# Zero-filling the extra expert items' rows of `item_rows` from a scratch area in the shared "plain" region during the layer-0 feed-forward

A Trainium2 kernel in raw Bass, reviewed for correctness before it was run.

## The reference

~~~python
import jax, jax.numpy as jnp
from jax import lax
import numpy as np
D_MODEL = 1024
BATCH = 1
SEQ = 256
DEPTH = 2
DEC_BATCH = 8
DEC_SEQ = 8
PAST_LEN = 2048
PAGE_SIZE = 128
MIX_WIDTH = D_MODEL
SGU_HEADS = 4
SGU_WIDTH = MIX_WIDTH // 2
SGU_HEAD_DIM = SGU_WIDTH // SGU_HEADS
CHUNK = 128
POOL_WINDOWS = (2, 4, 8, 16)
POOL_GROUPS = len(POOL_WINDOWS)
POOL_WIDTH = MIX_WIDTH - SGU_WIDTH
POOL_GROUP_DIM = POOL_WIDTH // POOL_GROUPS
POOL_BUF = max(POOL_WINDOWS) - 1
IN_WIDTH = 2 * SGU_WIDTH + POOL_WIDTH
D_FF = 7 * D_MODEL // 2
N_EXPERTS = 8
TOP_K = 2
N_DENSE = (DEPTH + 1) // 2
N_MOE = DEPTH // 2
EPS = 1e-6
kernel_name = 'hybrid_sgu_pool_adaln_decoder_step'
def rmsnorm(x, g):
    xf = x.astype(jnp.float32)
    xf = xf * lax.rsqrt(jnp.mean(xf * xf, axis=-1, keepdims=True) + EPS)
    return xf.astype(x.dtype) * g
def head_layernorm(v, g, b):
    B, L, _ = v.shape
    vf = v.astype(jnp.float32).reshape(B, L, SGU_HEADS, SGU_HEAD_DIM)
    mu = jnp.mean(vf, axis=-1, keepdims=True)
    var = jnp.mean(jnp.square(vf - mu), axis=-1, keepdims=True)
    vn = ((vf - mu) * lax.rsqrt(var + EPS)).reshape(B, L, SGU_WIDTH)
    return vn.astype(v.dtype) * g + b
def adaln_params(c, w, b):
    mod = jax.nn.silu(c) @ w + b
    return jnp.split(mod[:, None, :], 6, axis=-1)
def modulate(x, g, shift, scale):
    return rmsnorm(x, g) * (1 + scale) + shift
def chunk_sgu(u, v_raw, g, b, sgu_w, sgu_b, chunk):
    B, L, _ = v_raw.shape
    v = head_layernorm(v_raw, g, b)
    vc = v.reshape(B, L // chunk, chunk, SGU_HEADS, SGU_HEAD_DIM)
    mask = jnp.tril(jnp.ones((chunk, chunk), dtype=bool))
    w = jnp.where(mask[None], sgu_w[:, :chunk, :chunk], 0).astype(v.dtype)
    bias = sgu_b[:, :chunk].T[None, None, :, :, None]
    mixed = jnp.einsum('hts,bnshd->bnthd', w, vc) + bias
    y = u * mixed.reshape(B, L, SGU_WIDTH)
    return y, v
def pool_mix(buf, p, pos, pool_w, pool_scale):
    B, L, _ = p.shape
    xpad = jnp.concatenate([buf.astype(p.dtype), p], axis=1)
    cs = jnp.cumsum(xpad.astype(jnp.float32), axis=1)
    cs = jnp.concatenate([jnp.zeros((B, 1, POOL_WIDTH), jnp.float32), cs], axis=1)
    pf = p.astype(jnp.float32)
    outs = []
    for gi, win in enumerate(POOL_WINDOWS):
        lo, hi = gi * POOL_GROUP_DIM, (gi + 1) * POOL_GROUP_DIM
        wsum = cs[:, POOL_BUF + 1:, lo:hi] - cs[:, POOL_BUF + 1 - win:POOL_BUF + 1 - win + L, lo:hi]
        cnt = jnp.minimum(win, pos + 1).astype(jnp.float32)[None, :, None]
        outs.append(wsum / cnt - pf[:, :, lo:hi])
    d = jnp.concatenate(outs, axis=-1).astype(p.dtype).reshape(B, L, POOL_GROUPS, POOL_GROUP_DIM)
    y = jnp.einsum('blgc,gcd->blgd', d, pool_w).reshape(B, L, POOL_WIDTH) * pool_scale
    return y, xpad[:, -POOL_BUF:]
def swiglu(h, w1, w3, w2):
    return (jax.nn.silu(h @ w1) * (h @ w3)) @ w2
def moe_swiglu(h, router_w, w1, w3, w2):
    B, L, D = h.shape
    t = h.reshape(B * L, D)
    logits = (t @ router_w).astype(jnp.float32)
    top_v, top_i = lax.top_k(logits, TOP_K)
    gates = jax.nn.softmax(top_v, axis=-1)
    out = jnp.zeros((B * L, D), jnp.float32)
    for e in range(N_EXPERTS):
        w_e = jnp.sum(jnp.where(top_i == e, gates, 0.0), axis=-1)
        out = out + w_e[:, None] * swiglu(t, w1[e], w3[e], w2[e]).astype(jnp.float32)
    return out.astype(h.dtype).reshape(B, L, D)
def setup_inputs(seed: int = 0) -> dict:
    key = jax.random.key(seed)
    ks = jax.random.split(key, 32)
    f32 = jnp.float32
    nrm = lambda k, shape, s: jax.random.normal(k, shape, f32) * s
    gain = lambda k, shape: 1.0 + nrm(k, shape, 0.02)
    return {
        'x_prompt': nrm(ks[0], (BATCH, SEQ, D_MODEL), 1.0),
        'x_sample': nrm(ks[1], (DEC_BATCH, DEC_SEQ, D_MODEL), 1.0),
        'state_pool': nrm(ks[2], (DEPTH, DEC_BATCH, POOL_BUF, POOL_WIDTH), 1.0),
        'c_prompt': nrm(ks[3], (BATCH, D_MODEL), 1.0),
        'c_sample': nrm(ks[4], (DEC_BATCH, D_MODEL), 1.0),
        'norm1_g': gain(ks[5], (DEPTH, D_MODEL)),
        'norm2_g': gain(ks[6], (DEPTH, D_MODEL)),
        'ada_w': nrm(ks[7], (DEPTH, D_MODEL, 6 * D_MODEL), 0.5 * D_MODEL ** -0.5),
        'ada_b': nrm(ks[8], (DEPTH, 6 * D_MODEL), 0.02),
        'w_in': nrm(ks[9], (DEPTH, D_MODEL, IN_WIDTH), D_MODEL ** -0.5),
        'v_norm_g': gain(ks[10], (DEPTH, SGU_WIDTH)),
        'v_norm_b': nrm(ks[11], (DEPTH, SGU_WIDTH), 0.02),
        'sgu_w': nrm(ks[12], (DEPTH, SGU_HEADS, CHUNK, CHUNK), CHUNK ** -0.5),
        'sgu_b': 1.0 + nrm(ks[13], (DEPTH, SGU_HEADS, CHUNK), 0.1),
        'pool_w': nrm(ks[14], (DEPTH, POOL_GROUPS, POOL_GROUP_DIM, POOL_GROUP_DIM), POOL_GROUP_DIM ** -0.5),
        'pool_scale': 1.0 + nrm(ks[15], (DEPTH, POOL_WIDTH), 0.1),
        'branch_a_g': gain(ks[16], (DEPTH, SGU_WIDTH)),
        'branch_b_g': gain(ks[17], (DEPTH, POOL_WIDTH)),
        'w_out': nrm(ks[18], (DEPTH, MIX_WIDTH, D_MODEL), MIX_WIDTH ** -0.5),
        'ffn_w1': nrm(ks[19], (N_DENSE, D_MODEL, D_FF), D_MODEL ** -0.5),
        'ffn_w3': nrm(ks[20], (N_DENSE, D_MODEL, D_FF), D_MODEL ** -0.5),
        'ffn_w2': nrm(ks[21], (N_DENSE, D_FF, D_MODEL), D_FF ** -0.5),
        'router_w': nrm(ks[22], (N_MOE, D_MODEL, N_EXPERTS), D_MODEL ** -0.5),
        'moe_w1': nrm(ks[23], (N_MOE, N_EXPERTS, D_MODEL, D_FF), D_MODEL ** -0.5),
        'moe_w3': nrm(ks[24], (N_MOE, N_EXPERTS, D_MODEL, D_FF), D_MODEL ** -0.5),
        'moe_w2': nrm(ks[25], (N_MOE, N_EXPERTS, D_FF, D_MODEL), D_FF ** -0.5),
        'final_g': gain(ks[26], (D_MODEL,)),
    }
def reference(x_prompt, x_sample, state_pool, c_prompt, c_sample, norm1_g, norm2_g, ada_w, ada_b,
              w_in, v_norm_g, v_norm_b, sgu_w, sgu_b, pool_w, pool_scale, branch_a_g, branch_b_g,
              w_out, ffn_w1, ffn_w3, ffn_w2, router_w, moe_w1, moe_w3, moe_w2, final_g):
    pos_p = jnp.arange(x_prompt.shape[1], dtype=jnp.int32)
    pos_s = PAST_LEN + jnp.arange(x_sample.shape[1], dtype=jnp.int32)
    buf_p0 = jnp.zeros((x_prompt.shape[0], POOL_BUF, POOL_WIDTH), x_prompt.dtype)
    def run_layer(l, x, c, buf, pos, chunk):
        sh1, sc1, gt1, sh2, sc2, gt2 = adaln_params(c, ada_w[l], ada_b[l])
        h = modulate(x, norm1_g[l], sh1, sc1)
        z = h @ w_in[l]
        u = jax.nn.gelu(z[..., :SGU_WIDTH])
        v_raw = jax.nn.gelu(z[..., SGU_WIDTH:2 * SGU_WIDTH])
        p = z[..., 2 * SGU_WIDTH:]
        ya, v = chunk_sgu(u, v_raw, v_norm_g[l], v_norm_b[l], sgu_w[l], sgu_b[l], chunk)
        yb, new_buf = pool_mix(buf, p, pos, pool_w[l], pool_scale[l])
        mix = jnp.concatenate([rmsnorm(ya, branch_a_g[l]), rmsnorm(yb, branch_b_g[l])], axis=-1) @ w_out[l]
        x = x + gt1 * mix
        h = modulate(x, norm2_g[l], sh2, sc2)
        if l % 2 == 0:
            f = swiglu(h, ffn_w1[l // 2], ffn_w3[l // 2], ffn_w2[l // 2])
        else:
            f = moe_swiglu(h, router_w[l // 2], moe_w1[l // 2], moe_w3[l // 2], moe_w2[l // 2])
        x = x + gt2 * f
        return x, new_buf, v
    xp, xs = x_prompt, x_sample
    bufs_p, bufs_s, vs_p, vs_s = [], [], [], []
    for l in range(DEPTH):
        xp, bp, vp = run_layer(l, xp, c_prompt, buf_p0, pos_p, CHUNK)
        xs, bs, vsm = run_layer(l, xs, c_sample, state_pool[l], pos_s, x_sample.shape[1])
        bufs_p.append(bp)
        bufs_s.append(bs)
        vs_p.append(vp[:, -CHUNK:])
        vs_s.append(vsm)
    y_prompt = rmsnorm(xp, final_g)
    y_sample = rmsnorm(xs, final_g)
    pool_state_prompt = jnp.stack(bufs_p, axis=0)
    pool_state_sample = jnp.stack(bufs_s, axis=0)
    chunk_v_prompt = jnp.stack(vs_p, axis=0)
    chunk_v_sample = jnp.stack(vs_s, axis=0)
    return (y_prompt, y_sample, pool_state_prompt, pool_state_sample, chunk_v_prompt, chunk_v_sample)
_drawn_inputs = setup_inputs
def setup_inputs(seed=0):
    import zlib
    import numpy as np
    out = dict(_drawn_inputs(seed))
    spreads = {}
    factors = {'norm2_g': 3.449,
     'v_norm_g': 2.907,
     'v_norm_b': 2.82,
     'branch_a_g': 6.145,
     'branch_b_g': 6.316,
     'final_g': 2.777}
    for name, (base, spread) in spreads.items():
        noise = np.random.default_rng([zlib.crc32(name.encode()), seed]).standard_normal(out[name].shape)
        drawn = base * np.exp(spread * noise) if base else spread * noise
        out[name] = __import__('jax').numpy.asarray(drawn.astype(out[name].dtype))
    for name, factor in factors.items():
        out[name] = (out[name] * factor).astype(out[name].dtype)
    return out
~~~

## The kernel before

This version passed the check below.

Parts that the change does not touch are left out, as marked.

~~~python
from contextlib import ExitStack
import numpy as np
import concourse.bass as bass
import concourse.mybir as mybir
F32 = mybir.dt.float32
F32R = mybir.dt.float32r
I32 = mybir.dt.int32
U32 = mybir.dt.uint32
ALU = mybir.AluOpType
ACT = mybir.ActivationFunctionType
AX = mybir.AxisListType
P = 128
D = 1024
KD = D // P
DEPTH = 2
NP_TOK = 256
NSEQ = 8
TS = 8
NS_TOK = NSEQ * TS
T = NP_TOK + NS_TOK
VBLK = (0, P, T - P)
BLK = [P, P, NS_TOK]
NBLK = len(BLK)
ROWS = 1 + NSEQ
NMOD = 6 * KD
QROWS = 32
H = 4
HALF = 512
BUF = 15
WIN = (2, 4, 8, 16)
BIAS_ROW = 96
PADP = 16
DFF = 3584
B = 512
KB = B // P
NSTEP = DFF // B
E = 8
EPS = 1e-6
NV = 84
R_N1, R_N2, R_ADAB, R_PS, R_AG, R_BG, R_FG = 0, 8, 16, 64, 68, 72, 76
RAW = 6
SPL = 3
EXTRA_MAX = 4
NI = E + EXTRA_MAX
AHEAD = 2
N_IN, N_OUT, N_FFN = 6, 4, 6 * NSTEP
FIRST_MOD = [(0, c) for c in range(4)]
IN_MOD = [[(l, c) for c in range(4, 10)] for l in range(DEPTH)]
GATE_MOD = [[(l, 10), (l, 11)] for l in range(DEPTH)]
NEXT_MOD = [(1, c) for c in range(4)]
# ... lines 51 to 56 left out
PARTS = ([("ada", FIRST_MOD)] + mixer_parts(0) + [("ada", NEXT_MOD[0:1]), ("out", 0, 1), ("ada", NEXT_MOD[1:]),
         ("ffn", 0, N_FFN)] + mixer_parts(1) + [("out", 1, 1)])
KIND = []
BLOCK = {}
START, START_S = {}, {}
# ... lines 62 to 74 left out
ROW_BANK = {n: 6 + n % 2 for n in range(n_plain // 2)}
FOLD_BANK = {n: 5 for n in range(n_plain // 2)}
# ... lines 77 to 82 left out
U_OF_PLAIN = [u for u, (plain, _) in enumerate(KIND) if plain]
U_OF_SPLIT = [u for u, (plain, _) in enumerate(KIND) if not plain]
U_MOE, S_MOE = len(KIND), n_split
S_IN = [START_S["in", l] for l in range(DEPTH)]
S_OUT = [START_S["out", l] for l in range(DEPTH)]
U_FFN, S_FFN = START["ffn", 0], START_S["ffn", 0]
def build_program(nc):
# ... lines 90 to 101 left out
    d = {n: nc.dram_tensor(f"in_{n}", s, F32, kind="ExternalInput").ap() for n, s in shapes.items()}
    d['tok_rows'] = nc.dram_tensor("tok_rows", (T, D), F32, kind="Internal").ap()
    d['item_rows'] = nc.dram_tensor("item_rows", (NI * P, D), F32, kind="Internal").ap()
    o = [nc.dram_tensor(f"out_{i}", s, F32, kind="ExternalOutput").ap() for i, s in enumerate(out_shapes)]
    with ExitStack() as ctx:
        write_program(nc, ctx, d, o)
def write_program(nc, ctx, d, o):
    def sb(name, shape, dt=F32):
        return ctx.enter_context(nc.sbuf_tensor(name, shape, dt))
    def sem(name):
        return ctx.enter_context(nc.semaphore(name))
# ... lines 113 to 117 left out
    ebase = sb("ebase", [P, E])
    raw = sb("raw", [P, RAW, KB, B])
    w_hi = sb("w_hi", [P, SPL, KB, B], F32R)
    w_lo = sb("w_lo", [P, SPL, KB, B], F32R)
    def views(name, dt, *phases):
        size = max(sum(int(np.prod(sh)) for sh in ph) for ph in phases)
# ... lines 124 to 138 left out
    (h_hi, h_lo, g_hi, g_lo), (xs_hi, xs_lo, gt_hi, gt_lo, gt2_hi, gt2_lo) = views(
        "split", F32R,
        [(KD, T), (KD, T), (KB, T), (KB, T)],
        [(KD, P), (KD, P), (KB, P), (KB, P), (KB, P), (KB, P)])
    x = sb("x", [P, KD, T])
    hf = sb("hf", [P, KD, T])
    sq = hf
    rstd = sb("rstd", [P, T])
    stdt = rstd
    mod = sb("mod", [P, DEPTH, NMOD, ROWS])
    gain = sb("gain", [P, DEPTH, 2, KD, ROWS])
    modrow = sb("modrow", [P, B])
    cT = sb("cT", [P, KD, QROWS])
    fold = sb("fold", [P, ROWS])
    ident = sb("ident", [P, P])
    ones = sb("ones", [P, P])
    below = sb("below", [P, P])
    iota = sb("iota", [P, P])
    eps = sb("eps", [P, 1])
    (vng, vnb, pw, gw, gs), (x_tok,) = views(
        "mix", F32, [(HALF,), (HALF,), (H, P), (DEPTH, H, P), (DEPTH, H, NS_TOK)], [(NBLK, D)])
    pp = sb("pp", [P, H, PADP + NP_TOK])
    sp_ = sb("sp_", [P, DEPTH, H, NSEQ, BUF + TS])
    rcnt = sb("rcnt", [P, H, PADP])
    first = sb("first", [P, H, PADP])
    pst = sb("pst", [P, HALF])
    g_bias = pst[BIAS_ROW:BIAS_ROW + 1].rearrange("p (h t) -> p h t", t=P)
    v_stat = sb("v_stat", [P, NBLK * H, 6])
    v_std = sb("v_std", [P, NBLK * H])
    v_rstd = sb("v_rstd", [P, NBLK * H])
    smp = sb("smp", [P, 2, NS_TOK])
    rw = sb("rw", [P, KD, E])
    logit = sb("logit", [P, NBLK, E])
    top = sb("top", [P, NBLK, 8])
    topi = sb("topi", [P, NBLK, 8], U32)
    topf = sb("topf", [P, NBLK, 8])
    pos = sb("pos", [P, 2, NBLK])
    gate = sb("gate", [P, 2, NBLK])
    dtop = sb("dtop", [P, NBLK])
    etop = sb("etop", [P, NBLK])
    pidx = sb("pidx", [P, 1])
    eoff = sb("eoff", [P, E])
    tab = sb("tab", [P, EXTRA_MAX + 1])
    inj = sb("inj", [P, E])
    inj2 = sb("inj2", [P, E])
    table = sb("table", [P, EXTRA_MAX + 1], I32)
    idx_now = sb("idx_now", [P, 1], U32)
    ((_, xtok, gw_raw, gs_raw, buf_raw), (uT, v_gelu, v_norm, wa, wb, wsa, wsb), (facc, _, silu_t),
     (htok, xs_tok, e_silu, e_g, e_y, gt2s, oh, chosen, rank, over1, posn, tmpe,
      thr, tokid, at_least, item_id, item_no, slot_no,
      idx_f, posi_f, dsum, y_ss, y_sd, y_rs)) = views(
        "plain", F32,
        [(H, T), (NBLK, D), (DEPTH * H, P), (DEPTH * H, P), (DEPTH, HALF)],
        [(H, T), (NBLK, HALF), (NBLK, HALF), (H, PADP + NP_TOK), (H, PADP + NP_TOK),
         (H, NSEQ, BUF + TS), (H, NSEQ, BUF + TS)],
        [(KD, T), (H * T + NBLK * D - KD * T,), (KB, T)],
        [(NBLK, D), (D,), (B,), (B,), (D,), (D,),
         (2, NBLK, E), (NBLK, E), (NBLK, E), (NBLK, E), (NBLK, E), (NBLK, E),
         (NI + 3,), (2, NBLK), (2 * NBLK, NI + 3), (2 * NBLK, NI + 2), (2 * NBLK,), (2 * NBLK,),
         (NI + 2,), (2, NBLK), (NBLK,), (NBLK,), (NBLK,), (NBLK,)])
    idx, posi = idx_f.bitcast(U32), posi_f.bitcast(U32)
    g_f = silu_t
    yb = v_gelu.rearrange("p a b -> p (a b)")[:, 0:H * T].rearrange("p (a b) -> p a b", b=T)
    hrow = hf[:].rearrange("p a b -> p (a b)")
    crow, cs_row = hrow[0:ROWS, 0:D], hrow[0:ROWS, D:2 * D]
    fgain = pp[:].rearrange("p a b -> p (a b)")[:, 0:D]
    gt2p = sp_[:].rearrange("p l a b c -> p (l a b c)")[:, 0:D]
    slot_oh = hrow[:, 0:2 * NBLK * P].rearrange("p (q s) -> p q s", s=P)
    xrow = x[:].rearrange("p a b -> p (a b)")
    y0 = [htok[:, b, :] for b in range(NBLK)]
    y1 = [hrow[:, 0:D], hrow[:, D:2 * D], xrow[:, 0:D]]
    vrow = hrow[0:NV, 2 * D:2 * D + DEPTH * P].rearrange("p (a b) -> p a b", b=P)
    NEWROWS = NS_TOK + BUF
    sps = hrow[:, 0:H * NEWROWS].rearrange("p (h t) -> p h t", t=NEWROWS)
    iota_i = rstd[:, 0:P].bitcast(I32)
    ps = ctx.enter_context(nc.psum_tensor("ps", [P, 8, 512], F32))
    raw_in = [sem(f"raw_in{i}") for i in range(RAW)]
    hi_ready = sem("hi_ready")
    lo_ready = sem("lo_ready")
    split_used = sem("split_used")
    plain_used = sem("plain_used")
    c_in = sem("c_in")
    vec_in = sem("vec_in")
    x_in = sem("x_in")
    aux_in = sem("aux_in")
    gw_in = sem("gw_in")
    rw_in = sem("rw_in")
    y_stored = sem("y_stored")
    zeroed = sem("zeroed")
    const = sem("const")
    c_zero = sem("c_zero")
    fold_ready = sem("fold_ready")
    pool_step = sem("pool_step")
    dve = sem("dve")
    act_c = sem("act_c")
# ... lines 234 to 260 left out
    st_tr = sem("st_tr")
    st_cp = sem("st_cp")
    stored = sem("stored")
    v_stored = sem("v_stored")
    f_silu = sem("f_silu")
    f_mul = sem("f_mul")
    f_hi = sem("f_hi")
    f_lo = sem("f_lo")
    f_add = sem("f_add")
    log_mm = sem("log_mm")
    tok_tr = sem("tok_tr")
    tok_cp = sem("tok_cp")
    tok_out = sem("tok_out")
    xtok_tr = sem("xtok_tr")
    xtok_cp = sem("xtok_cp")
    gt2_wide = sem("gt2_wide")
    gt2_tr = sem("gt2_tr")
    gt2_cp = sem("gt2_cp")
    fg_in = sem("fg_in")
    slot_ready = sem("slot_ready")
    idx_mm = sem("idx_mm")
    idx_ready = sem("idx_ready")
    idx_cp = sem("idx_cp")
    idx_seen = sem("idx_seen")
    pos_int = sem("pos_int")
    top_done = sem("top_done")
    exp_done = sem("exp_done")
    chosen_r = sem("chosen_r")
    rank_mm = sem("rank_mm")
    routed = sem("routed")
    gath = sem("gath")
    xs_tr = sem("xs_tr")
    xlo = sem("xlo")
    xhi = sem("xhi")
    e_si = sem("e_si")
    e_mu = sem("e_mu")
    e_tr = sem("e_tr")
    e_hi = sem("e_hi")
    e_lo = sem("e_lo")
    y_cp = sem("y_cp")
    y_out = sem("y_out")
    y_free = sem("y_free")
    y_in = [sem(f"y_in{b}") for b in range(NBLK)]
    y_gate = sem("y_gate")
    y_sum = sem("y_sum")
    y_std = sem("y_std")
    y_done = sem("y_done")
    mixed = sem("mixed")
    mixed_hi = sem("mixed_hi")
    layer_in = sem("layer_in")
    N_C, N_VEC, N_X = 2, 8, 3
    block = ctx.enter_context(nc.Block())
    def wblock(w, r, c):
        return w[r * B:(r + 1) * B, c * B:(c + 1) * B].rearrange("(k p) n -> p k n", p=P)
    def step_units(w1, w3, w2, s):
        up = [wblock(w1, 0, s), wblock(w1, 1, s), wblock(w3, 0, s), wblock(w3, 1, s)] if s < NSTEP else []
        return up + ([wblock(w2, s - 1, 0), wblock(w2, s - 1, 1)] if s else [])
    def dyn_units(w1, w3, w2, s):
        def blk(w, r):
            return w[r * B:(r + 1) * B, bass.ts(s, B)].rearrange("(k p) n -> p k n", p=P)
        down = w2[bass.ts(s - 1, B), :]
        return [blk(w1, 0), blk(w1, 1), blk(w3, 0), blk(w3, 1)] + [
            down[:, c * B:(c + 1) * B].rearrange("(k p) n -> p k n", p=P) for c in range(2)]
    @block.sync
    def _(sp):
        def load(u, src):
            if u >= RAW:
                plain, n = KIND[u - RAW]
                sp.wait_ge(plain_used if plain else lo_ready, n + 1)
            sp.dma_start(raw[:, u % RAW], src).then_inc(raw_in[u % RAW], 16)
        def load_ada(blocks):
            for l, c in blocks:
                for r in range(2):
                    load(U_OF_PLAIN[2 * BLOCK[l, c] + r], wblock(d['ada_w'][l], r, c))
        def load_in(l, j):
            load(U_OF_SPLIT[S_IN[l] + j], wblock(d['w_in'][l], j % 2, j // 2))
        def load_out(l, j):
            load(U_OF_SPLIT[S_OUT[l] + j], wblock(d['w_out'][l], j % 2, j // 2))
        def load_mixer(l):
# ... lines 340 to 381 left out
        sp.wait_ge(routed, 1)
        n_items = sp.value_load(table[0:1, EXTRA_MAX:EXTRA_MAX + 1], min_val=E, max_val=E + EXTRA_MAX)
        with sp.If(n_items > E):
            with sp.Fori(E, n_items) as i:
# ... lines 386 to 401 left out
    def _(gp):
# ... lines 403 to 417 left out
        step(g.memset(ones[:], 1.0))
        step(g.memset(gs_raw, 0.0))
        g.memset(eps[:], EPS).then_inc(const, 1)
        for b in range(NSEQ):
            for l in range(DEPTH):
                gp.dma_start(gs_raw[b * TS:(b + 1) * TS, l * H:(l + 1) * H, NS_TOK + b * TS:NS_TOK + (b + 1) * TS],
                             d['sgu_w'][l, :, 0:TS, 0:TS].rearrange("h t s -> t h s")).then_inc(aux_in, 16)
        gp.dma_start(buf_raw[0:NSEQ * BUF], d['state_pool'].rearrange("l b r c -> (b r) l c")).then_inc(aux_in, 16)
        load_layer(0)
        for l in range(DEPTH):
            gp.dma_start(o[3][l, :, 0:BUF - TS, :], d['state_pool'][l, :, TS:BUF, :]).then_inc(stored, 16)
        g.affine_select(out=below[:], in_=ones[:], compare_op=ALU.is_gt, fill=0.0, base=0,
                        pattern=[[1, P]], channel_multiplier=-1)
        step(g.iota(iota_i[:], pattern=[[1, P]], base=0, channel_multiplier=0))
        step(g.tensor_copy(iota[:], iota_i[:]))
        step(g.iota(idx_now[:].bitcast(I32), pattern=[[1, 1]], base=0, channel_multiplier=1))
        step(g.tensor_copy(pidx[:], idx_now[:].bitcast(I32)))
        g.memset(pp[:, :, 0:PADP], 0.0)
        g.memset(logit[:], 0.0).then_inc(zeroed, 1)
        g.memset(idx_now[:], 0).then_inc(y_free, 1)
        gp.wait_ge(prep_cp, 4)
        step(g.affine_select(out=gw[:], in_=gw[:], compare_op=ALU.is_ge, fill=0.0, base=0,
                             pattern=[[0, DEPTH * H], [1, P]], channel_multiplier=-1))
        g.affine_select(out=gs[:], in_=gs[:], compare_op=ALU.is_ge, fill=0.0, base=P - NS_TOK,
                        pattern=[[0, DEPTH * H], [1, NS_TOK]], channel_multiplier=-1).then_inc(masked, 1)
        for l in range(DEPTH):
            gp.wait_ge(p_out, 2 * (l + 1))
            ssrc = sp_[:, l]
            for j, w in enumerate(WIN):
                sdst, half = (wsb if j % 2 else wsa), w // 2
                ins = g.tensor_tensor(sdst[:, j:, :, w - 1:], ssrc[:, j:, :, w - 1:],
                                      ssrc[:, j:, :, w - 1 - half:BUF + TS - half], ALU.add)
                if j < 3:
                    step(ins)
                ssrc = sdst
            ins.then_inc(win_s, 1)
            gp.wait_ge(v_done, l + 1)
            gp.dma_start(o[4][l, 0], v_norm[:, 1, :]).then_inc(v_stored, 16)
            gp.dma_start(o[5][l].rearrange("b t c -> (b t) c"), v_norm[NS_TOK:P, 2, :]).then_inc(v_stored, 16)
            gp.wait_ge(st_cp, l + 1)
            gp.dma_start(o[2][l, 0], pst[NS_TOK:NS_TOK + BUF]).then_inc(stored, 16)
            gp.dma_start(o[3][l, :, BUF - TS:, :], pst[0:NS_TOK]).then_inc(stored, 16)
            if l + 1 < DEPTH:
                gp.wait_ge(gate_mm, l + 1)
                gp.wait_ge(pool_mm, H * (l + 1))
                load_layer(l + 1)
        for b in range(NBLK):
            n = BLK[b]
            gp.wait_ge(tok_cp, b + 1)
            gp.dma_start(d['tok_rows'][b * P:b * P + n, :], htok[0:n, b, :]).then_inc(tok_out, 16)
        gp.dma_start(fgain, d['final_g'].partition_broadcast(P)).then_inc(fg_in, 16)
        def fetch():
            gp.indirect_dma_start(xs_tok, None, d['tok_rows'],
                                  bass.IndirectOffsetOnAxis(ap=idx_now[:, 0:1], axis=0)).then_inc(gath, 16)
        gp.wait_ge(idx_ready, 1)
        gp.wait_ge(tok_out, 16 * NBLK)
        step(g.tensor_copy(idx_now[:], idx[:, 0:1]))
        fetch()
        gp.wait_ge(xs_tr, 1)
        step(g.tensor_copy(idx_now[:], idx[:, 1:2]))
        fetch()
        gp.wait_ge(routed, 1)
        n_items = gp.value_load(table[0:1, EXTRA_MAX:EXTRA_MAX + 1], min_val=E, max_val=NI)
        with gp.Fori(0, n_items) as i:
            gp.wait_ge(xs_tr, i + 2)
            g.tensor_copy(idx_now[:], idx[:, bass.ds(i + 2, 1)]).then_inc(idx_cp, 1)
            gp.wait_ge(idx_cp, i + 1)
            g.nop().then_inc(idx_seen, 1)
            fetch()
            gp.wait_ge(y_cp, i + 2)
            gp.dma_start(d['item_rows'][bass.ts(i, P), :], e_y).then_inc(y_out, 16)
            gp.wait_ge(y_out, i * 16 + 16)
            g.nop().then_inc(y_free, 1)
        gp.wait_ge(pos_int, 1)
        for b in range(NBLK):
            n = BLK[b]
            for j, y in enumerate((y0, y1)):
                gp.indirect_dma_start(y[b][0:n], None, d['item_rows'],
                                      bass.IndirectOffsetOnAxis(ap=posi[0:n, j, b:b + 1], axis=0)).then_inc(y_in[b], 16)
    @block.scalar
    def _(act):
        a = nc.scalar
        cur = [0]
# ... lines 501 to 522 left out
        for b in range(2):
            act.dma_start(xtok[:, b, :], d['x_prompt'][0, b * P:(b + 1) * P, :]).then_inc(x_in, 16)
        act.dma_start(xtok[0:NS_TOK, 2, :], d['x_sample'].rearrange("b t d -> (b t) d")).then_inc(x_in, 16)
        act.dma_start(gw_raw, d['sgu_w'].rearrange("l h t s -> t (l h) s")).then_inc(gw_in, 16)
        act.dma_start(rw[:], d['router_w'][0].rearrange("(k p) e -> p k e", p=P)).then_inc(rw_in, 16)
        act.wait_ge(c_in, 16 * N_C)
# ... lines 529 to 534 left out
            a.activation(modrow[:], ps[:, ROW_BANK[n], :], ACT.Copy).then_inc(row_out, 1)
        def std(n, bank, width):
            act.wait_ge(ssum, n + 1)
            a.activation(stdt[:], ps[:, bank, 0:T], ACT.Sqrt, scale=1.0 / width, bias=eps[:]).then_inc(std_ready, 1)
        def norm_std(l, which):
            n = 2 * l + which
            for k in range(0, KD, 2):
                if n == 1 and k == 4:
                    hi_to(S_FFN + 2)
                if n:
                    act.wait_ge(x_new, 4 * (n - 1) + k // 2 + 1)
                else:
                    act.wait_ge(x_cp, k + 2)
                a.activation(sq[:, k:k + 2, :], x[:, k:k + 2, :], ACT.Square).then_inc(sq_ready, 1)
            std(4 * l + 3 * which, 0, D)
        def norm_affine(l, which):
            n = 2 * l + which
            if n == 2:
                hi_to(S_IN[l] + 2)
            for b in range(KD // 2 + 1):
                if b < KD // 2:
                    act.wait_ge(scaled, 4 * n + b + 1)
                    for k in (2 * b, 2 * b + 1):
                        a.activation(hf[:, k, 0:NP_TOK], hf[:, k, 0:NP_TOK], ACT.Identity,
                                     scale=gain[:, l, which, k, 0:1],
                                     bias=mod[:, l, 3 * KD * which + k, 0:1]).then_inc(affine, 1)
                if n == 1 and b == 1:
                    ada(*NEXT_MOD[3])
                if b >= 1 and n < 3:
                    act.wait_ge(affine, 8 * n + 2 * b)
                    a.activation(h_hi[:, 2 * b - 2:2 * b, 0:T], hf[:, 2 * b - 2:2 * b, :], ACT.Copy).then_inc(hhi, 1)
        def project_in(l):
            s = S_IN[l]
            f = IN_MOD[l]
            hi_to(s + 3)
            ada(*f[0])
            act.wait_ge(split_used, s + 2)
            if l:
                act.wait_ge(h_ready, 12 * l)
            a.activation(uT[:], ps[:, 0:H, 0:T], ACT.Gelu_apprx_tanh).then_inc(u_out, 1)
            ada(*f[1])
            hi_to(s + 4)
            ada(*f[2])
            hi_to(s + 5)
            act.wait_ge(split_used, s + 4)
            a.activation(v_gelu[:], ps[:, 4:4 + NBLK, :], ACT.Gelu_apprx_tanh).then_inc(v_out, 1)
            ada(*f[3])
            hi_to(s + 6)
            act.wait_ge(v_var, l + 1)
            a.activation(v_std[:], v_mv[:, :, 1], ACT.Sqrt, bias=eps[:]).then_inc(v_sd, 1)
            ada(*f[4])
            act.wait_ge(split_used, s + 6)
            a.activation(pp[:, :, PADP:], ps[:, 0:H, 0:NP_TOK], ACT.Copy).then_inc(p_out, 1)
            for gi in range(H):
                a.activation(sp_[:, l, gi, :, BUF:], ps[:, gi, NP_TOK:T].rearrange("p (b t) -> p b t", t=TS),
                             ACT.Copy)
            a.activation(sps[:, :, 0:NS_TOK], ps[:, 0:H, NP_TOK:T], ACT.Copy)
            a.activation(sps[:, :, NS_TOK:], ps[:, 0:H, NP_TOK - BUF:NP_TOK], ACT.Copy).then_inc(p_out, 1)
            act.wait_ge(st_tr, l + 1)
            if l:
                act.wait_ge(stored, 16 * (2 + 2 * l))
            a.activation(pst[0:NEWROWS], ps[0:NEWROWS, 4, :], ACT.Copy).then_inc(st_cp, 1)
        def mix_hi(l, k0, n_mix):
            for k in range(0, H, 2):
                act.wait_ge(mixed, n_mix + k // 2 + 1)
                a.activation(h_hi[:, k0 + k:k0 + k + 2, 0:T], hf[:, k0 + k:k0 + k + 2, :], ACT.Copy).then_inc(mixed_hi, 1)
        def mixer(l):
            ada(*IN_MOD[l][5])
            hi_to(S_OUT[l] + 3)
            def yb_copy(gi):
                act.wait_ge(pool_mm, H * l + gi + 1)
                a.activation(yb[:, gi, :], ps[:, 4, 0:T], ACT.Copy,
                             scale=vec[:, l, R_PS + gi:R_PS + gi + 1]).then_inc(yb_done, 1)
            yb_copy(0)
            yb_copy(1)
            ada(*GATE_MOD[l][0])
            act.wait_ge(ya_done, l + 1)
            for k in range(0, H, 2):
                a.activation(sq[:, k:k + 2, :], uT[:, k:k + 2, :], ACT.Square).then_inc(sq_ready, 1)
            std(4 * l + 1, 0, HALF)
            yb_copy(2)
# ... lines 616 to 642 left out
        def ffn_silu(used):
            act.wait_ge(split_used, used)
            a.activation(silu_t[:], ps[:, 0:KB, 0:T], ACT.Silu).then_inc(f_silu, 1)
        def ffn_hi(used, mul, out=g_hi):
            act.wait_ge(split_used, used)
            act.wait_ge(f_mul, mul)
            a.activation(out[:, 0:KB, :], g_f[:], ACT.Copy).then_inc(f_hi, 1)
        s0 = S_FFN
        hi_to(s0 + 4)
# ... lines 652 to 703 left out
        act.wait_ge(routed, 1)
        n_items = act.value_load(table[0:1, EXTRA_MAX:EXTRA_MAX + 1], min_val=E, max_val=NI)
        with act.Fori(0, n_items) as i:
            def e_up(j, s=None):
# ... lines 708 to 757 left out
    def _(ve):
# ... lines 759 to 778 left out
        ve.wait_ge(const, 1)
        v.tensor_reduce(fold[:], ident[:].rearrange("p (q c) -> p c q", q=KB)[:, 0:ROWS, :], AX.X,
                        ALU.add).then_inc(fold_ready, 1)
        ve.wait_ge(prep_tr, 1)
# ... lines 783 to 863 left out
        def project_in(l):
# ... lines 865 to 874 left out
            for j in range(NBLK * H):
                ins = v.bn_stats(v_stat[:, j, :], v_gelu[:, j // H, (j % H) * P:(j % H + 1) * P])
            step(ins)
            for j in range(NBLK * H):
# ... lines 879 to 885 left out
            for j in range(NBLK * H):
                cols = slice((j % H) * P, (j % H + 1) * P)
                ins = v.tensor_scalar(v_norm[:, j // H, cols], v_gelu[:, j // H, cols], v_mv[:, j, 0:1],
                                      v_rstd[:, j:j + 1], ALU.subtract, ALU.mult)
            step(ins)
            step(v.tensor_tensor(v_norm[:], v_norm[:], vng[:].unsqueeze(1).to_broadcast([P, NBLK, HALF]),
                                 ALU.mult))
            v.tensor_tensor(v_norm[:], v_norm[:], vnb[:].unsqueeze(1).to_broadcast([P, NBLK, HALF]),
                            ALU.add).then_inc(v_done, 1)
            ada_add(*f[3])
            ada_add(*f[4])
        def pooled(l):
            ve.wait_ge(p_out, 2 * (l + 1))
            n, src = PADP + NP_TOK, pp
            for j, w in enumerate(WIN):
                dst, half, lo_ = (wb if j % 2 else wa), w // 2, PADP - (16 - w)
                step(v.tensor_tensor(dst[:, j:, lo_:n], src[:, j:, lo_:n], src[:, j:, lo_ - half:n - half], ALU.add))
                src = dst
            ve.wait_ge(win_s, l + 1)
            for j, w in enumerate(WIN):
                ws, wss = (wa, wsa) if j % 2 == 0 else (wb, wsb)
                dj, djs = (wb, wsb) if j % 2 == 0 else (wa, wsa)
                v.scalar_tensor_tensor(out=dj[:, j, 2 * PADP:], in0=ws[:, j, 2 * PADP:], scalar=1.0 / w,
                                       in1=pp[:, j, 2 * PADP:], op0=ALU.mult, op1=ALU.subtract)
# ... lines 910 to 913 left out
            for j in range(H):
                dj = wb if j % 2 == 0 else wa
                ins = v.tensor_tensor(dj[:, j, PADP:2 * PADP], first[:, j, :], pp[:, j, PADP:2 * PADP], ALU.subtract)
            ins.then_inc(d_done, 1)
# ... lines 918 to 931 left out
        def mixer(l):
            pooled(l)
            lo_to(S_OUT[l] + 2)
            ve.wait_ge(gate_mm, l + 1)
            v.tensor_tensor(uT[:], uT[:], ps[:, 0:H, 0:T], ALU.mult).then_inc(ya_done, 1)
            ada_add(*IN_MOD[l][5])
            lo_to(S_OUT[l] + 3)
            branch_scale(l, 4 * l + 2, uT, 0, R_AG)
            for key in GATE_MOD[l]:
                ada_add(*key)
# ... lines 942 to 983 left out
        def ffn_mul(used, n):
            ve.wait_ge(split_used, used)
            ve.wait_ge(f_silu, n)
            v.tensor_tensor(g_f[:], silu_t[:], ps[:, KB:2 * KB, 0:T], ALU.mult).then_inc(f_mul, 1)
        def ffn_lo(n, hi_=g_hi, out=g_lo):
            ve.wait_ge(f_hi, n)
            ve.wait_ge(f_mul, n)
            v.tensor_tensor(out[:, 0:KB, :], g_f[:], hi_[:, 0:KB, :].bitcast(F32), ALU.subtract).then_inc(f_lo, 1)
        def ffn_add(c, used, own):
            ve.wait_ge(split_used, used)
            ve.wait_ge(f_add, own)
            half = facc[:, 4 * c:4 * c + 4, :]
            v.tensor_tensor(half, half, ps[:, 4 * c:4 * c + 4, 0:T], ALU.add).then_inc(f_add, 1)
        s0, s1, u1 = S_FFN, S_FFN + 4, U_FFN + 4
        v.memset(facc[:], 0.0).then_inc(f_add, 2)
        lo_to(s0 + 6)
        ffn_mul(s0 + 4, 1)
# ... lines 1001 to 1020 left out
        ve.wait_ge(f_add, 15)
        for k in range(0, KB, 2):
            residual(0, 5 * KD, k, facc[:, k:k + 2, :])
        ffn_add(1, s1 + 38, 15)
        ve.wait_ge(f_add, 16)
        for k in range(KB, KD, 2):
            residual(0, 5 * KD, k, facc[:, k:k + 2, :])
        norm(1, 0)
        project_in(1)
# ... lines 1030 to 1053 left out
        v.tensor_tensor(chosen[:], oh[:, 0], oh[:, 1], ALU.add).then_inc(chosen_r, 1)
        v.tensor_scalar(thr[:], iota[:, 0:NI + 3], float(P), None, ALU.mult)
        for b in range(NBLK):
            ins = v.tensor_scalar(tokid[:, :, b], ident[:, 0:2], 0.0, float(b * P), ALU.mult, ALU.add)
# ... lines 1058 to 1082 left out
        places = pos[:].rearrange("p j b -> p (j b)")
        step(v.tensor_tensor(at_least[:], places.unsqueeze(2).to_broadcast([P, 2 * NBLK, NI + 3]),
                             thr[:].unsqueeze(1).to_broadcast([P, 2 * NBLK, NI + 3]), ALU.is_ge))
        v.tensor_tensor(item_id[:], at_least[:, :, 0:NI + 2], at_least[:, :, 1:NI + 3], ALU.subtract)
        step(v.tensor_reduce(item_no[:], at_least[:, :, 1:NI + 3], AX.X, ALU.add))
        step(v.scalar_tensor_tensor(out=slot_no[:], in0=item_no[:], scalar=-float(P), in1=places,
                                    op0=ALU.mult, op1=ALU.add))
        v.tensor_tensor(item_id[:], item_id[:], tokid[:].rearrange("p j b -> p (j b)").unsqueeze(2).to_broadcast(
            [P, 2 * NBLK, NI + 2]), ALU.mult)
        ve.wait_ge(tok_tr, NBLK)
        for q in range(2 * NBLK):
            ins = v.tensor_scalar(slot_oh[:, q, :], iota[:], slot_no[:, q:q + 1], None, ALU.is_equal)
        ins.then_inc(slot_ready, 1)
        ve.wait_ge(idx_mm, 1)
        v.tensor_copy(idx[:], ps[:, 0, 0:NI + 2]).then_inc(idx_ready, 1)
        v.tensor_copy(posi[:], pos[:]).then_inc(pos_int, 1)
        ve.wait_ge(exp_done, 1)
# ... lines 1100 to 1103 left out
        step(v.tensor_tensor(ext2[:], ebase[:], ext[:], ALU.add))
        for j in range(EXTRA_MAX):
            v.tensor_scalar(inj[:], ebase[:], float(j), None, ALU.is_le)
            step(v.tensor_scalar(inj2[:], ext2[:], float(j), None, ALU.is_gt))
            step(v.tensor_tensor(inj[:], inj[:], inj2[:], ALU.mult))
            step(v.tensor_tensor(inj[:], inj[:], iota[:, 0:E], ALU.mult))
            step(v.tensor_reduce(tab[:, j:j + 1], inj[:], AX.X, ALU.add))
        step(v.tensor_scalar(tab[:, EXTRA_MAX:], ext2[:, E - 1:E], float(E), None, ALU.add))
        v.tensor_copy(table[:], tab[:]).then_inc(routed, 1)
        def xs_split_lo(n):
# ... lines 1114 to 1118 left out
        ve.wait_ge(routed, 1)
        n_items = ve.value_load(table[0:1, EXTRA_MAX:EXTRA_MAX + 1], min_val=E, max_val=E + EXTRA_MAX)
        with ve.Fori(0, n_items) as i:
            def e_lo_unit(j, s=None):
# ... lines 1123 to 1175 left out
    def _(pe):
# ... lines 1177 to 1191 left out
        for k in range(KD):
            if k >= 2:
                pe.wait_ge(x_cp, k - 1)
            for b in range(NBLK):
                n = BLK[b]
                ins = t_.transpose(ps[:, 2 + k % 2, b * P:b * P + n], xtok[0:n, b, k * P:(k + 1) * P],
                                   ident[0:n, 0:n])
            ins.then_inc(prep_tr, 1)
        def ada(l, c):
# ... lines 1201 to 1203 left out
            for r in range(2):
                u = U_OF_PLAIN[2 * n + r]
                pe.wait_ge(raw_in[u % RAW], 16 * (u // RAW + 1))
                for k in range(KB):
                    ins = t_.matmul(ps[QROWS * k:QROWS * (k + 1), ROW_BANK[n], :], cT[:, r * KB + k, :],
                                    raw[:, u % RAW, k, :], start=(r == 0), stop=(r == 1))
                ins.then_inc(plain_used, 1)
# ... lines 1211 to 1240 left out
        for l in range(DEPTH):
            if l:
                pe.wait_ge(prep_cp, 3)
            for h in range(H):
                t_.transpose(ps[:, 4, h * P:(h + 1) * P], gw_raw[:, l * H + h, :], ident[:])
                ins = t_.transpose(ps[:, 5, h * NS_TOK:(h + 1) * NS_TOK], gs_raw[0:NS_TOK, l * H + h, :],
                                   ident[0:NS_TOK, 0:NS_TOK])
            ins.then_inc(prep_tr, 1)
        def buffers(l, bank):
            for gi in range(H):
                n = NSEQ * BUF
                ins = t_.transpose(ps[:, bank, gi * n:(gi + 1) * n], buf_raw[0:NSEQ * BUF, l, gi * P:(gi + 1) * P],
                                   ident[0:n, 0:n])
            ins.then_inc(prep_tr, 1)
# ... lines 1255 to 1264 left out
        def project_in(l):
            s = S_IN[l]
            for c in range(3):
                for r in range(2):
# ... lines 1269 to 1279 left out
                    wh, wl = unit(s + 2 * c + r)
                    for k in range(KB):
                        kk = r * KB + k
                        if c == 0:
                            pe.wait_ge(h_ready, 12 * l + kk // 2 + 1)
# ... lines 1285 to 1303 left out
        def mix_gate(l):
# ... lines 1305 to 1308 left out
            for h in range(H):
                hc = slice(h * P, (h + 1) * P)
                bias_one = ones[BIAS_ROW:BIAS_ROW + 1, :]
                for n in range(2):
                    tk = slice(n * P, (n + 1) * P)
                    t_.matmul(ps[:, h, tk], v_norm[:, n, hc], gw[:, l, h, :], start=True, stop=False)
                    t_.matmul(ps[:, h, tk], bias_one, g_bias[:, h, :], start=False, stop=True)
                tk = slice(NP_TOK, T)
                t_.matmul(ps[:, h, tk], v_norm[NS_TOK:P, 2, hc], gs[NS_TOK:P, l, h, :], start=True, stop=False)
                ins = t_.matmul(ps[:, h, tk], bias_one,
                                g_bias[:, h, 0:TS].unsqueeze(1).to_broadcast([1, NSEQ, TS]),
# ... lines 1320 to 1324 left out
        def mix_pool(l, gi):
            if gi:
                pe.wait_ge(yb_done, H * l + gi)
            else:
                pe.wait_ge(d_done, l + 1)
                pe.wait_ge(st_cp, l + 1)
            dj, djs = (wb, wsb) if gi % 2 == 0 else (wa, wsa)
            t_.matmul(ps[:, 4, 0:NP_TOK], pw[:, gi, :], dj[:, gi, PADP:], start=True, stop=True)
            t_.matmul(ps[:, 4, NP_TOK:T], pw[:, gi, :], djs[:, gi, :, BUF:], start=True,
# ... lines 1334 to 1353 left out
        def project_out(l):
            s = S_OUT[l]
            for c in range(2):
                for r in range(2):
# ... lines 1358 to 1363 left out
                    pe.wait_ge(h_ready, 12 * l + 4 + 2 * (r + 1))
                    for k in range(KB):
                        kk = r * KB + k
                        for m in range(4):
                            mc = slice(m * P, (m + 1) * P)
# ... lines 1369 to 1381 left out
        def up(wh, wl, r, bank0, fresh=False):
            for k in range(KB):
                kk = r * KB + k
                if fresh:
                    pe.wait_ge(h_ready, 8 + kk // 2 + 1)
# ... lines 1387 to 1393 left out
        def down(wh, wl, bank0, gh=g_hi, gl=g_lo):
            for k in range(KB):
                for m in range(4):
                    mc = slice(m * P, (m + 1) * P)
                    out = ps[:, bank0 + m, 0:T]
                    t_.matmul(out, wh[:, k, mc], gh[:, k, :], start=(k == 0), stop=False)
                    t_.matmul(out, wh[:, k, mc], gl[:, k, :], start=False, stop=False)
                    ins = t_.matmul(out, wl[:, k, mc], gh[:, k, :], start=False, stop=(k == KB - 1))
            ins.then_inc(split_used, 1)
        def ffn_unit(j, per):
# ... lines 1404 to 1410 left out
        with pe.Fori(1, NSTEP) as s:
            per = (s - 1) * 6
            for j in range(4):
                if j == 0:
                    pe.wait_ge(f_add, s * 2 - 1)
                    pe.wait_ge(f_silu, s)
                if j == 2:
                    pe.wait_ge(f_mul, s)
                    pe.wait_ge(f_add, s * 2)
                up(*ffn_unit(j, per), j % 2, 4 * (j // 2))
            ffn_down(s)
            pe.wait_ge(f_silu, s + 1)
            down(*ffn_unit(4, per), 0)
            pe.wait_ge(f_mul, s + 1)
# ... lines 1425 to 1485 left out
        for q in range(2 * NBLK):
            n = BLK[q % NBLK]
            ins = t_.matmul(ps[:, 0, 0:NI + 2], slot_oh[0:n, q, :], item_id[0:n, q, :], start=(q == 0),
                            stop=(q == 2 * NBLK - 1))
        ins.then_inc(idx_mm, 1)
# ... lines 1491 to 1493 left out
        pe.wait_ge(routed, 1)
        n_items = pe.value_load(table[0:1, EXTRA_MAX:EXTRA_MAX + 1], min_val=E, max_val=E + EXTRA_MAX)
        with pe.Fori(0, n_items) as i:
            def e_unit(j, s=None):
# ... lines 1498 to 1500 left out
            def e_up(w, r, bank):
                for k in range(KB):
                    kk = r * KB + k
                    ins = mm3(ps[:, bank, :], xs_hi[:, kk, :], xs_lo[:, kk, :], w[0][:, k, :], w[1][:, k, :],
# ... lines 1505 to 1552 left out
~~~

## The change

The change gives the rows of `item_rows` that belong to the optional extra expert items a defined value of zero before the MoE layer runs. A new view, `zero_rows`, is carved from the unused gap between `facc` and `silu_t`. GpSimd clears it once the layer-0 feed-forward has begun and stores it four times, once for each extra item. ScalarE waits for those stores before layer 1 uses the region again.

~~~diff
--- before.py
+++ after.py
@@ -182,17 +182,17 @@
     inj = sb("inj", [P, E])
     inj2 = sb("inj2", [P, E])
     table = sb("table", [P, EXTRA_MAX + 1], I32)
     idx_now = sb("idx_now", [P, 1], U32)
-    ((_, xtok, gw_raw, gs_raw, buf_raw), (uT, v_gelu, v_norm, wa, wb, wsa, wsb), (facc, _, silu_t),
+    ((_, xtok, gw_raw, gs_raw, buf_raw), (uT, v_gelu, v_norm, wa, wb, wsa, wsb), (facc, zero_rows, _, silu_t),
      (htok, xs_tok, e_silu, e_g, e_y, gt2s, oh, chosen, rank, over1, posn, tmpe,
       thr, tokid, at_least, item_id, item_no, slot_no,
       idx_f, posi_f, dsum, y_ss, y_sd, y_rs)) = views(
         "plain", F32,
         [(H, T), (NBLK, D), (DEPTH * H, P), (DEPTH * H, P), (DEPTH, HALF)],
         [(H, T), (NBLK, HALF), (NBLK, HALF), (H, PADP + NP_TOK), (H, PADP + NP_TOK),
          (H, NSEQ, BUF + TS), (H, NSEQ, BUF + TS)],
-        [(KD, T), (H * T + NBLK * D - KD * T,), (KB, T)],
+        [(KD, T), (D,), (H * T + NBLK * D - KD * T - D,), (KB, T)],
         [(NBLK, D), (D,), (B,), (B,), (D,), (D,),
          (2, NBLK, E), (NBLK, E), (NBLK, E), (NBLK, E), (NBLK, E), (NBLK, E),
          (NI + 3,), (2, NBLK), (2 * NBLK, NI + 3), (2 * NBLK, NI + 2), (2 * NBLK,), (2 * NBLK,),
          (NI + 2,), (2, NBLK), (NBLK,), (NBLK,), (NBLK,), (NBLK,)])
@@ -296,8 +296,9 @@
     e_mu = sem("e_mu")
     e_tr = sem("e_tr")
     e_hi = sem("e_hi")
     e_lo = sem("e_lo")
+    zero_out = sem("zero_out")
     y_cp = sem("y_cp")
     y_out = sem("y_out")
     y_free = sem("y_free")
     y_in = [sem(f"y_in{b}") for b in range(NBLK)]
@@ -457,8 +458,12 @@
             gp.wait_ge(st_cp, l + 1)
             gp.dma_start(o[2][l, 0], pst[NS_TOK:NS_TOK + BUF]).then_inc(stored, 16)
             gp.dma_start(o[3][l, :, BUF - TS:, :], pst[0:NS_TOK]).then_inc(stored, 16)
             if l + 1 < DEPTH:
+                gp.wait_ge(f_silu, 1)
+                step(g.memset(zero_rows, 0.0))
+                for e in range(E, NI):
+                    gp.dma_start(d['item_rows'][e * P:(e + 1) * P, :], zero_rows).then_inc(zero_out, 16)
                 gp.wait_ge(gate_mm, l + 1)
                 gp.wait_ge(pool_mm, H * (l + 1))
                 load_layer(l + 1)
         for b in range(NBLK):
@@ -570,8 +575,9 @@
             ada(*f[0])
             act.wait_ge(split_used, s + 2)
             if l:
                 act.wait_ge(h_ready, 12 * l)
+                act.wait_ge(zero_out, 16 * EXTRA_MAX)
             a.activation(uT[:], ps[:, 0:H, 0:T], ACT.Gelu_apprx_tanh).then_inc(u_out, 1)
             ada(*f[1])
             hi_to(s + 4)
             ada(*f[2])
~~~

## The check

The check is the build for the chip, then a run in the instruction-level simulator with its race detector on. The run must end, and the outputs must be finite and agree with the reference within bounds. The ways it can end:

A. it passes
B. a data race: two accesses to the same memory (SBUF, PSUM or DRAM) that nothing orders, a PSUM bank conflict among them
C. a semaphore race: a wait that different increments can meet, or an increment or clear that is not ordered with a wait and can change what the wait sees
D. deadlock or hang: instructions wait on each other for ever, whether the build finds the cycle, the simulator stops, or the run times out
E. NaN or inf turns up in an output or on the way
F. wrong values: finite, but they differ from the reference by more than the check allows
G. a read of memory that was never written or still holds another tile's data, or an access out of bounds
H. the build refuses the kernel: no space, an operand or instruction that the hardware rules do not allow, or a check of the builder such as low-precision accumulation
I. the chip stops the program with an error

## The review, before the run

**Layout.** With T = 320, `facc` covers words 0–2560 of the plain region. `zero_rows` covers 2560–3584, the remaining pad 3584–4352, and `silu_t` still starts at 4352. The pad is 768 words, so the total size and the other offsets do not move.

In the mixer phase, `uT` is 0–1280, `v_gelu` 1280–2816, `v_norm` 2816–4352 and `wa` starts at 4352. `zero_rows` therefore lies over the last 256 words of `v_gelu`, all of `v_norm` block 0 (2816–3328) and the first 256 words of block 1 (3328–3840). `yb` ends at 2560 and is not touched.

**Compute users of the old bytes.** `gp.wait_ge(f_silu, 1)` follows ScalarE's first Silu, which waits on `split_used` from the first feed-forward matmuls. TensorE issues those after its `mix_gate` reads of `v_norm`, and those reads follow `v_done` from VectorE. PE, DVE and ACT accesses to the old bytes are ordered before the memset.

**DMA users of the old bytes.** This is the place of least trust. In the same l = 0 trip GpSimd issues `gp.dma_start(o[4][l, 0], v_norm[:, 1, :]).then_inc(v_stored, 16)`, which reads words 3328–3840 on all partitions. It is asynchronous, and issuing it earlier on the same engine does not order its reads before a later GpSimd instruction. The Trainium skill's page "DMA: Bandwidth & Descriptors" makes the completion semaphore the ordering a kernel has.

Between that store and `step(g.memset(zero_rows, 0.0))` GpSimd waits only on `st_cp` and `f_silu`. Neither count depends on `v_stored`: `st_cp` is ScalarE's copy of the pool rows, and `f_silu` follows matmuls.

The completion that `v_stored` reports has to be ordered before `v_norm` is written again. In the old layout that first happens in layer 1, because `facc` stops at 2560 and `silu_t` starts at 4352. Nothing visible on the path to `f_silu` = 1 waits on it, and the old code had no reason to. Words 3328–3584 are thus read by the store and overwritten by the memset with no order between them. A wait for `v_stored` at 32 before the memset would close this. Many microseconds separate the two in practice, so the values would probably be right, but a detector that follows semaphores reports it. The `o[5]` store reads block 2 (3840–4352), clear of `zero_rows`.

**Reuse after the zero stores.** The four stores give `zero_out` 64, and `act.wait_ge(zero_out, 16 * EXTRA_MAX)` asks for 64. It stands before layer 1's `uT` write, so `v_gelu` follows it on ScalarE and `v_norm` follows `v_out` on VectorE. This is safe.

**DRAM rows.** The zero stores cover items 8–11. The loop's later `item_rows` stores follow `routed`, which comes after the layer-1 mixer and hence after the `zero_out` wait. The final gathers are later still. This is safe.

**Memset to store.** `step(...)` is this queue's idiom for waiting on `pool_step`, so the stores see zeros. Both sides of each store are [128, 1024] F32.

**Deadlock.** GpSimd now reaches `load_layer(1)` only after `f_silu` is 1. That load feeds the layer-1 mixer. The layer-0 feed-forward needs weights from SP and `h_ready`, neither of which depends on it. No cycle was found.

**Semaphores.** The increments of `f_silu` visible here come from ScalarE alone, and a threshold of 1 stays met. `zero_out` has only its four increments and one wait, for the full count.

**Numerics and bounds.** Valid item rows are still overwritten by their items. The new rows are finite and within the 12·128 rows of `item_rows`.

Chances: A 0.14, B 0.78, C 0.02, D 0.02, E 0.005, F 0.01, G 0.01, H 0.01, I 0.005.

Forecast: B

## The result

The version failed with a data race.

~~~text
RaceCondition: Single-core race (core 0)
WRITE(plain) without proper synchronization with prior op READ(plain) that updates v_stored to 16, but this WRITE only waited on v_stored >= 0. The prior op is SDMA packets on SWDGE queue 0 (qPoolDynamic) engines 0,1,2,3,4,5,6,7,8,9,10,11,12,13,14,15 (#23 on engine 0).
Prior Instruction I-581 :  PL DMACopy wait:S[v_done]>=1 out=[dt.float32@out_4_set:[[512, 128], [1, 512]]] in=[dt.float32@plain_set+3328:[[8000, 128], [1, 512]]] queue=qPoolDynamic mode=Copy oob_is_err=True cce_op=AluOpType.bypass single_packet=False ant_dge_precooked=False  update:S[v_stored]+=16
Current Instruction I-587 :  PL Memset wait:S[f_silu]>=1 out=[dt.float32@plain_set+2560:[[8000, 128], [1, 1024]]] mode=Const constant=0  update:S[pool_step]++1
~~~

## The repair

A later version passed the same check. Against the failing version:

~~~diff
--- before.py
+++ after.py
@@ -453,25 +453,26 @@
                 ssrc = sdst
             ins.then_inc(win_s, 1)
             gp.wait_ge(v_done, l + 1)
             gp.dma_start(o[4][l, 0], v_norm[:, 1, :]).then_inc(v_stored, 16)
             gp.dma_start(o[5][l].rearrange("b t c -> (b t) c"), v_norm[NS_TOK:P, 2, :]).then_inc(v_stored, 16)
             gp.wait_ge(st_cp, l + 1)
             gp.dma_start(o[2][l, 0], pst[NS_TOK:NS_TOK + BUF]).then_inc(stored, 16)
             gp.dma_start(o[3][l, :, BUF - TS:, :], pst[0:NS_TOK]).then_inc(stored, 16)
             if l + 1 < DEPTH:
+                gp.wait_ge(gate_mm, l + 1)
+                gp.wait_ge(pool_mm, H * (l + 1))
+                load_layer(l + 1)
                 gp.wait_ge(f_silu, 1)
+                gp.wait_ge(v_stored, 32 * (l + 1))
                 step(g.memset(zero_rows, 0.0))
                 for e in range(E, NI):
                     gp.dma_start(d['item_rows'][e * P:(e + 1) * P, :], zero_rows).then_inc(zero_out, 16)
-                gp.wait_ge(gate_mm, l + 1)
-                gp.wait_ge(pool_mm, H * (l + 1))
-                load_layer(l + 1)
         for b in range(NBLK):
             n = BLK[b]
             gp.wait_ge(tok_cp, b + 1)
             gp.dma_start(d['tok_rows'][b * P:b * P + n, :], htok[0:n, b, :]).then_inc(tok_out, 16)
         gp.dma_start(fgain, d['final_g'].partition_broadcast(P)).then_inc(fg_in, 16)
         def fetch():
             gp.indirect_dma_start(xs_tok, None, d['tok_rows'],
                                   bass.IndirectOffsetOnAxis(ap=idx_now[:, 0:1], axis=0)).then_inc(gath, 16)
         gp.wait_ge(idx_ready, 1)
~~~

## Which parts matter

Each of these was run through the same check:

- only the part of the repair at lines 462 to 463 (from `gp.wait_ge(f_silu, 1)`) of the failing version: failed with a data race ("RaceCondition: Single-core race (core 0) / READ(mix) without proper synchronization with prior op WRITE(mix) that updates layer_in to 176, but this READ only waited on layer_in >= 128. The prior op is SDMA packets on SWDGE queue 0 (qPoolDynamic) engines 0,1,2,3,4,5,6,7,8,9,10,11,12,13,14,15 (#37 on engine 0). / Prior Instruction I-604 :  PL DMACopy out=[dt.float32@mix_set:[[3072, 128], [1, 512]]] in=[dt.float32@in_v_norm_g_set+512:[[0, 128], [1, 512]]] queue=qPoolDynamic mode=Copy oob_is_err=True cce_op=AluOpType.bypass single_packet=False ant_dge_precoo")
- only the part of the repair at lines 466 to 468 (from `gp.wait_ge(gate_mm, l + 1)`) of the failing version: failed with a data race, as before

## Why

**The fault.** The lines are `gp.dma_start(o[4][l, 0], v_norm[:, 1, :]).then_inc(v_stored, 16)` and, later in the same trip, `step(g.memset(zero_rows, 0.0))`. Both touch the `plain` region, through views from different phases.

- `v_norm` starts at word 2816: `uT` takes 4·320 = 1280 words and `v_gelu` takes 3·512 = 1536. Block 1 is therefore words 3328–3840.
- `zero_rows` follows `facc`, which takes 8·320 = 2560 words, so it covers words 2560–3584.
- The overlap is words 3328–3584 on all 128 partitions.

The tool message gives the same numbers: the DMA reads `plain_set+3328` for 512 words, and the memset writes `plain_set+2560` for 1024 words.

**Order of events.** The store can start once `v_done` is at least 1 and runs asynchronously on the SDMA engines. GpSimd issues the other stores, then waits for `f_silu` to reach 1, then clears `zero_rows`. That branch is taken only for l = 0.

No wait in that chain depends on the store's completion, so the message says the write "only waited on v_stored >= 0". Compute readers of `v_norm` are covered by `f_silu`. The DMA reader is not: `v_stored` reports its completion, and nothing GpSimd waits for before the memset covers it. Before the change, the layer-0 feed-forward views used words 0–2560 and 4352 onward, so nothing in that phase wrote those bytes.

**What repairs it.** `gp.wait_ge(v_stored, 32 * (l + 1))` sits between the `f_silu` wait and the memset. At l = 0 it asks for 32, the full count of both `v_norm` stores. With it, the `o[4]` and `o[5]` reads have finished before the memset can start. This is a real cure: the bytes still overlap, but the wait orders the store's read before the memset's write.

**The rest of the repair.** It moves the `gate_mm` wait, the `pool_mm` wait and `load_layer(l + 1)` ahead of the zero stores. The two part runs split this move.

- The part at lines 466 to 468 only deletes the later copy and adds no `v_stored` wait. It failed with the race as before, so the deletion does not cure anything.
- The part at lines 462 to 463 brings in the `v_stored` wait. It failed elsewhere: a read of `mix` against a `layer_in` update to 176, when the reader waited for 128. The best reading is that this part inserts the early `load_layer(l + 1)` and leaves the old one in place, so layer 1's vectors are loaded twice. The complete repair passes and contains no change to any `layer_in` wait. An update to 176 therefore fits an extra load better than a fault of the wait. That race is a product of the partial edit.

In that second run the memset stands ahead of the leftover load on the GpSimd queue, and the reported DMA, `I-604`, has its input at `in_v_norm_g_set+512`, the second layer's row. If `I-604` belongs to the leftover load, GpSimd had passed the memset with no report. This supports the `v_stored` wait as the working line.

**Not settled.** No run has the `v_stored` wait without the move. The smallest repair the evidence supports is that single line in the failing version (not run). The code gives no reason why the move is needed for correctness. It lets layer 1's loads start without waiting behind `f_silu` and the store. The body of `load_layer` is left out, so the count of 176 is read from the message and is not derived.

## On a chip

Yes, it could do harm: if the memset overtook the store's reads, the first 256 columns of the layer-0 prompt rows written to `o[4]` could come out as zeros. This rests on the code and on the Trainium skill's "DMA: Bandwidth & Descriptors", which gives the full count on the completion semaphore as the sign that a DMA is done. Nothing shown measures how often the store would still be reading after `f_silu` reaches 1.

## The review in hindsight

The review found the fault and chose the right letter. The deciding step was to turn both views into word offsets and then list DMA readers of the old bytes apart from compute readers. It wrote "Neither count depends on `v_stored`: `st_cp` is ScalarE's copy of the pool rows, and `f_silu` follows matmuls." The tool named that same store and that same memset, with the missing `v_stored` wait.

It also separated the `o[5]` store (block 2, words 3840–4352) from the overlap, and the wait it proposed, `v_stored` at 32 before the memset, is the line the repair adds.

One weak spot did not affect the forecast: "Many microseconds separate the two in practice, so the values would probably be right" is a timing claim with no number behind it.

## What to carry to other kernels

When a gap in an overlaid region is given a new tenant, compute its word range and list every earlier user of those words, asynchronous DMA reads included. A wait that covers the compute readers need not cover a store still reading the same bytes. Wait on that store's completion semaphore, even when the same engine issued the store; where several stores in flight share the semaphore, as `o[4]` and `o[5]` share `v_stored`, the count has to cover all of them (32 here, not 16). When testing half of an edit that moves code, check that the half does not leave the moved call in twice or not at all.
